# A change to a kernel

A Trainium2 kernel in raw Bass. Each change is traced through the code before it is run; then its result is given, and at the end why.

## The inputs

From the reference program:

~~~python
D_MODEL = 1024
BATCH = 1
SEQ = 1024
DEPTH = 1
GMLP_WIDTH = 512
GMLP_GROUPS = 8
GMLP_HEAD = GMLP_WIDTH // GMLP_GROUPS
CHUNK = 128
S5_WIDTH = 256
S5_GROUP_CH = 16
S5_GROUPS = S5_WIDTH // S5_GROUP_CH
S5_STATE = 64
P_TOTAL = 2 * GMLP_WIDTH + S5_WIDTH + 2 * D_MODEL
N_EXPERTS = 16
CAPACITY_FACTOR = 2
EXPERT_FF = 2048
EPS = 1e-6
HEAD_DIM = 128
HEADS_PER_GROUP = 4
DILATION_GROUPS = ((128, 1), (512, 4), (2048, 16))
N_GROUPS = 3
ATT_WIDTH = HEADS_PER_GROUP * HEAD_DIM
QKV_WIDTH = N_GROUPS * ATT_WIDTH
BAND_BLOCK = 128
LRU_WIDTH = D_MODEL
LRU_BLOCKS = 16
LRU_BLOCK_DIM = LRU_WIDTH // LRU_BLOCKS
CONV_WIDTH = 4
LRU_C = 8.0
N_BRANCHES = 2
NORM_EPS = 1e-6
NEG_INF = -1e30
SPLIT_SIZES = (QKV_WIDTH, QKV_WIDTH, QKV_WIDTH, ATT_WIDTH, LRU_WIDTH, LRU_WIDTH, N_BRANCHES * D_MODEL)
IN_WIDTH = 3 * QKV_WIDTH + ATT_WIDTH + 2 * LRU_WIDTH + N_BRANCHES * D_MODEL
_drawn_inputs = setup_inputs
def setup_inputs(seed=0):
    out = dict(first_inputs(seed))
    for name, value in second_inputs(seed + 1).items():
        if name != "x":
            out[name + "_2"] = value
    return out
def setup_inputs(seed=0):
    import zlib
    import numpy as np
    out = dict(_drawn_inputs(seed))
    spreads = {}
    factors = {'norm1_g': 3.227,
     'b_gate': 8.0,
     'gmlp_ln_g': 6.155,
     'gmlp_ln_b': 5.856,
     's5_lam_re': 200.0,
     's5_lam_im': 24.304,
     's5_log_dt': 79.424,
     's5_b_re': 149.784,
     's5_b_im': 140.304,
     's5_c_re': 172.504,
     's5_c_im': 107.4,
     's5_b_glu': 23.855,
     'norm2_g': 4.029,
     'final_g': 2.755,
     'b_mod_2': 4.299,
     'g_pre_2': 3.155,
     'conv_b_2': 6.723,
     'b_rg_2': 64.0,
     'b_ig_2': 64.0,
     'g_post_2': 11.455}
    for name, (base, spread) in spreads.items():
        noise = np.random.default_rng([zlib.crc32(name.encode()), seed]).standard_normal(out[name].shape)
        drawn = base * np.exp(spread * noise) if base else spread * noise
        out[name] = __import__('jax').numpy.asarray(drawn.astype(out[name].dtype))
    for name, factor in factors.items():
        out[name] = (out[name] * factor).astype(out[name].dtype)
    return out
~~~

## The kernel

This version passes the check below. Parts that the changes do not touch are left out, as marked.

~~~python
from contextlib import ExitStack
import concourse.bass as bass
from concourse import mybir
F32 = mybir.dt.float32
F32R = mybir.dt.float32r
U32 = mybir.dt.uint32
ALU = mybir.AluOpType
ACT = mybir.ActivationFunctionType
AX_X = mybir.AxisListType.X
P = 128
SEQ = 1024
DM = 1024
KD = DM // P
NT = SEQ // P
HALF = 512
# ... lines 16 to 23 left out
EPS = 1e-6
# ... lines 25 to 32 left out
I_MOD, I_GATEROW, I_ATT = 38, 54, 62
I_GATT, I_A2, I_LRU, I_B2, I_WO2, N_STREAM = 98, 102, 114, 130, 146, 154
SPLIT_TILES = [i for i in range(N_STREAM) if i >= I_MERGE and not I_MOD <= i < I_ATT]
SPLIT_TILES[SPLIT_TILES.index(I_WOUT):SPLIT_TILES.index(I_WOUT) + 4] = [I_WOUT + j for j in (0, 2, 3, 1)]
HIGH_ON_ACT = [i for i in SPLIT_TILES if I_WOUT <= i < I_MOD or i >= I_WO2]
def slot_of(i):
    if i < I_MERGE:
        return i % 8
    if i < I_WOUT:
        return (i - I_MERGE) % 4
    if i < I_MOD:
        return i - I_WOUT
    if i < I_ATT:
# ... lines 46 to 52 stand in the diff
    return max((j for j in range(i) if slot_of(j) == slot_of(i)), default=None)
WOUT_ORDER = [(tt, 0) for tt in range(4)] + [(tt, 1) for tt in range(4)] + [(tt, h) for tt in range(4, 8) for h in range(2)]
COLS = {}
for _name, _n in (("norm1", 8), ("norm2", 8), ("pre", 8), ("b_gate", 16), ("b_glu", 2), ("b_mod", 16),
# ... lines 57 to 59 left out
def last_fill_of_tile(i):
# ... lines 61 to 66 left out
    if i < I_WOUT:
        pair, o = divmod(i - I_MERGE, 5)
        f = 2 * pair
        return 0, (("GA", f, 1), ("GB", f, 1), ("A", f + 1, 1), ("GA", f + 1, 1), ("GB", f + 1, 1))[o]
    if i < I_MOD:
        return 0, ("wout",) + WOUT_ORDER[-1]
    if i < I_GATEROW:
        return 0, ("modcol", (i - I_MOD) // 4)
    if i < I_ATT:
        return 0, ("gaterow", (i - I_GATEROW) // 4)
    if i < I_GATT:
        g, o = divmod(i - I_ATT, 12)
# ... lines 79 to 107 left out
        self.number, self.engine, self.nth, self.count = {}, [], [], {}
# ... lines 109 to 113 left out
    def bank(self, key):
        return self.banks[self.number[key] % 8]
    def wait_full(self, eng, key):
        eng.wait_ge(self.full, self.number[key] + 1)
        return self.bank(key)
    def wait_drained(self, eng, key):
        n = self.number[key]
        eng.wait_ge(self.drained[self.engine[n]], self.nth[n])
    def wait_free(self, pe, key):
        n = self.number[key] - 8
        if n >= 0:
            pe.wait_ge(self.drained[self.engine[n]], self.nth[n])
        return self.bank(key)
# ... lines 127 to 154 left out
        for name, engine in (("GA", "act"), ("GB", "act"), ("A", "dve"), ("B", "dve")):
# ... lines 156 to 186 left out
        for tt in range(8):
# ... lines 188 to 193 left out
        for tt in range(8):
# ... lines 195 to 228 left out
def build_program(nc, a, out):
    with ExitStack() as ctx:
        def sem(name):
            return ctx.enter_context(nc.semaphore(name))
# ... lines 233 to 252 left out
        def at(offset, *dims):
            placed[0] += 1
            return place(f"buffer{placed[0]}", offset, dims, F32)
        def part(name, offset, *dims):
            return place(name, offset, dims, F32R)
        K = 1024
# ... lines 259 to 261 left out
        ring_lo = part("ring_lo", 0, 8, KD, P)
        ring_hi = part("ring_hi", 8 * K, 8, KD, P)
        hT_hi = part("hT_hi", 16 * K, KD, SEQ)
        hT_lo = part("hT_lo", 43584, KD, SEQ)
        bra_hi = part("bra_hi", 24 * K, 4, SEQ)
        bra_lo = part("bra_lo", 12 * K, 4, SEQ)
        merged_hi = part("merged_hi", 16 * K, KD, SEQ)
        merged_lo = part("merged_lo", 24 * K, KD, SEQ)
        slots_lo = part("slots_lo", 26 * K, NS, FF)
        slots_hi = part("slots_hi", 12 * K, NH, FF)
        heT_hi = part("heT_hi", 4 * K, 16, P)
        heT_lo = part("heT_lo", 6 * K, 16, P)
        xsT_hi = part("xsT_hi", 8 * K, KD, P)
        xsT_lo = part("xsT_lo", 9 * K, KD, P)
        hT2_hi = part("hT2_hi", 16 * K, KD, SEQ)
        hT2_lo = part("hT2_lo", 24 * K, KD, SEQ)
        att_hi = part("att_hi", 12 * K, HEADS, SEQ)
# ... lines 279 to 284 stand in the diff
        GATE = at(52176, 1024)
        small = at(51776, 400)
        ident = small[:, 0:0 + 128]
        cols = small[:, 128:128 + N_COLS]
# ... lines 289 to 294 stand in the diff
        silu_c = small[:, 308:308 + 8]
        r8 = small[:, 316:316 + 16]
        s5d = small[:, 332:332 + 16]
        lru_s = small[:, 348:348 + 8]
        lru_ns = small[:, 356:356 + 8]
        g_cur = small[:, 364:364 + 1]
        idx_gather = small[:, 366:366 + 1].bitcast(U32)
        idx_scatter = small[:, 367:367 + 1].bitcast(U32)
# ... lines 303 to 308 stand in the diff
        uT = at(12 * K, 4, SEQ)
        vn = at(8 * K, NT, GW)
        S_g = at(8 * K, SG, TS, 16)
# ... lines 312 to 397 left out
        merged2 = at(32 * K, KD, SEQ)
# ... lines 399 to 402 left out
        th = at(12 * K, 2, SEQ)
        ii = at(14 * K, 2, SEQ)
        yl = at(40 * K, 8, SEQ)
# ... lines 406 to 417 stand in the diff
        mix_loaded, upb_loaded = sem("mix_loaded"), sem("upb_loaded")
        ident_ready = sem("ident_ready")
        tile_high_ready, tile_high_by_act, tile_split = sem("tile_high_ready"), sem("tile_high_by_act"), sem("tile_split")
# ... lines 421 to 429 left out
        merged2_high_ready, merged2_split = sem("merged2_high_ready"), sem("merged2_split")
        o_stored = [sem(f"o_stored{i}") for i in range(3)]
        comb_loaded, comb_used = [sem(f"comb_loaded{i}") for i in range(4)], sem("comb_used")
        squares_done = sem("squares_done")
        msq_ready = sem("msq_ready")
        root_ready = sem("root_ready")
        xn_ready = sem("xn_ready")
        full1, full2 = sem("full1"), sem("full2")
        drained1 = {"act": sem("act_drained1"), "dve": sem("dve_drained1")}
        drained2 = {"act": sem("act_drained2"), "dve": sem("dve_drained2")}
# ... lines 440 to 469 left out
        merged2_ready = sem("merged2_ready")
        out_ready, out_stored = sem("out_ready"), sem("out_stored")
        b1 = Banks(psum, full1, drained1)
# ... lines 473 to 484 stand in the diff
            return 16 + 8 * h + 4 * (phase - 2) if phase in (2, 3) else 8 * phase + 4 * h
        block = ctx.enter_context(nc.Block())
        @block.sync
        def _(sp):
            for tt in range(NT):
                sp.dma_start(xin[:, tt, :], a["x"][tt * P:(tt + 1) * P, :]).then_inc(x_loaded[tt], 16)
            def load_tile(i):
                old = tile_before(i)
                if old is not None:
                    g, o = divmod(old - I_ATT, 12)
                    if I_ATT <= old < I_GATT and 8 <= o < 11:
                        sp.wait_ge(v_tile_used, 3 * g + o - 7)
# ... lines 497 to 503 stand in the diff
            sp.wait_ge(T_cleared, 2)
            for j in range(8):
                b1.wait_drained(sp, ("KT", j))
            for j in range(TS):
                rows = slice(j * 16, (j + 1) * 16)
                sp.dma_start(T[rows, :, j * 16:P], KT[0:16, 0, :, 0:P - 16 * j]).then_inc(T_filled, 16)
                sp.dma_start(Tb[rows, :, 0:16 * (j + 1)], KT[0:16, 1, :, 16 * (TS - 1 - j):P]).then_inc(T_filled, 16)
            for i in range(I_MERGE, I_WOUT + 4):
                load_tile(i)
            sp.wait_ge(merged_split, 12)
            for i in range(I_WOUT + 4, I_MOD):
                load_tile(i)
            sp.wait_ge(full1, b1.number[("GB", 7, 1)] + 1)
            for tt in range(NT):
                sp.dma_start(x2in[:, tt, :], a["x"][tt * P:(tt + 1) * P, :]).then_inc(x_loaded[tt], 16)
# ... lines 519 to 524 left out
            for i in range(I_MOD, I_ATT):
                load_tile(i)
# ... lines 527 to 561 left out
            for i in range(I_ATT, I_ATT + 4):
                load_tile(i)
            sp.wait_ge(ys_added, 16 * NE)
            for tt in range(NT):
                sp.dma_start(xin3[:, tt, :], xacc[tt * P:(tt + 1) * P, :]).then_inc(x_loaded[tt], 16)
# ... lines 567 to 569 left out
            for i in range(I_ATT + 4, I_A2):
                load_tile(i)
# ... lines 572 to 576 left out
                sp.dma_start(Oin[tt], od[:, tt * P:(tt + 1) * P, 0:GW].rearrange("g p e -> p g e")).then_inc(
                    comb_loaded[tt], 16)
            for i in range(I_A2, I_LRU + 4):
# ... lines 580 to 595 stand in the diff
            n = [0]
            def step(ins):
                n[0] += 1
                ins.then_inc(pool_step, 1)
                pool.wait_ge(pool_step, n[0])
            def split_tiles(first, end):
                for i in SPLIT_TILES:
                    if first <= i < end:
                        raw = wait_tile(pool, i)
# ... lines 605 to 614 stand in the diff
            step(nc.gpsimd.memset(ident, 0.0))
            nc.gpsimd.affine_select(out=ident, in_=ident, compare_op=ALU.not_equal, fill=1.0, base=0,
                                    pattern=[[-1, P]], channel_multiplier=1).then_inc(ident_ready, 1)
# ... lines 618 to 633 left out
            split_tiles(I_MERGE, I_WOUT + 4)
            b1.wait_full(pool, ("A", 7, 1))
            split_tiles(I_WOUT + 4, I_MOD)
            pool.wait_ge(full1, b1.number[("wout",) + WOUT_ORDER[-1]] + 1)
# ... lines 638 to 662 left out
            split_tiles(I_ATT, I_ATT + 4)
            b2.wait_full(pool, ("hT", 15))
            for m in (mask_cur, mask_prev):
                step(nc.gpsimd.memset(m, 0.0))
            nc.gpsimd.affine_select(out=mask_cur, in_=mask_cur, compare_op=ALU.is_ge, fill=NEG, base=0,
                                    pattern=[[-1, P]], channel_multiplier=1).then_inc(masks_ready, 1)
# ... lines 669 to 677 stand in the diff
            def feature_tile(b, key, w, rhsT, h, nk):
                bank = b.wait_free(pe, key)
                for k in range(nk):
                    last = mm(bank[:], w[:, k, :], rhsT[:, k, h * HALF:(h + 1) * HALF], start=(k == 0), stop=(k == nk - 1))
                return last.then_inc(b.full, 1)
            def three_passes(bank, lhs, rhs, first, last):
                mm(bank, lhs[0], rhs[0], start=first, stop=False)
                mm(bank, lhs[0], rhs[1], start=False, stop=False)
                return mm(bank, lhs[1], rhs[0], start=False, stop=last)
            def split_feature_tile(b, key, w, rhsT, h, nk):
                bank = b.wait_free(pe, key)
                hs = slice(h * HALF, (h + 1) * HALF)
                for k in range(nk):
                    last = three_passes(bank[:], (w[0][:, k, :], w[1][:, k, :]), (rhsT[0][:, k, hs], rhsT[1][:, k, hs]),
                                        k == 0, k == nk - 1)
                return last.then_inc(b.full, 1)
            def columns_product(b, name, rows_hi, rows_lo, first_tile, split_ready):
                waited = set()
                for tt, h in WOUT_ORDER:
                    if tt not in waited:
                        split_ready(tt)
                        waited.add(tt)
                    bank = b.wait_free(pe, (name, tt, h))
                    if tt == 0:
                        for i in range(4):
                            wait_split_tile(pe, first_tile + 4 * h + i)
                    ts_, ss = slice(tt * P, (tt + 1) * P), slice(4 * h, 4 * h + 4)
                    for k in range(KD):
                        last = three_passes(bank[:], (rows_hi[:, k, ts_], rows_lo[:, k, ts_]),
                                            (ring_hi[:, ss, k, :], ring_lo[:, ss, k, :]), k == 0, k == KD - 1)
                    last.then_inc(b.full, 1)
# ... lines 709 to 815 left out
            for n_ in range(NT):
                pe.wait_ge(vn_ready, n_ + 1)
                bank = b1.wait_free(pe, ("z", n_))
# ... lines 819 to 839 left out
                    split_feature_tile(b1, ("GB", f, h), wgb, hT_parts, h, KD)
# ... lines 841 to 850 left out
                    feature_tile(b1, ("B", f, h), upb[:, 2 * f:2 * f + 2, :], brB, h, 2)
# ... lines 852 to 902 left out
            with pe.Fori(0, NE) as e:
# ... lines 904 to 937 left out
                for q in range(8):
                    w = slot_ready(16 + q)
                    for s in range(2):
# ... lines 941 to 943 left out
                        for h in range(2):
                            cs = slice(s * DM + h * HALF, s * DM + (h + 1) * HALF)
# ... lines 946 to 953 left out
            for g in range(3):
# ... lines 955 to 968 left out
                        split_feature_tile(b2, ("K", g, 2 * f + h), w, hT_parts, h, KD)
                for k in range(KD):
# ... lines 971 to 973 left out
                    for tt in range(NT):
# ... lines 975 to 977 left out
                        if k == KD - 1:
                            last.then_inc(full2, 1)
                    if k % 2 == 1 and k < KD - 1:
                        last.then_inc(v_tile_used, 1)
                def scores(tt):
                    for w_ in range(1 + has_previous(g, tt)):
# ... lines 984 to 987 left out
                        last.then_inc(full2, 1)
# ... lines 989 to 993 left out
                for tt in range(NT):
# ... lines 995 to 998 left out
                    for w_ in range(nw):
# ... lines 1000 to 1002 left out
                        last.then_inc(full2, 1)
# ... lines 1004 to 1009 left out
                    last.then_inc(full2, 1)
            for kind, x, h in GATT_ORDER:
                if kind == "OT":
# ... lines 1013 to 1016 left out
                    last.then_inc(full2, 1)
# ... lines 1018 to 1021 left out
            for f in range(8):
                if 0 < f < 7:
                    w = wait_split_tile(pe, I_A2 + A2_TILES.index(("GA", f + 1)))
                    for h in range(2):
                        split_feature_tile(b2, ("GA", f + 1, h), w, hT_parts, h, KD)
                if f % 2 == 0:
                    wa = wait_split_tile(pe, I_A2 + A2_TILES.index(("A", f)))
# ... lines 1029 to 1034 left out
            for q in range(5):
# ... lines 1036 to 1049 left out
                if q < 4:
                    for c in (2 * q, 2 * q + 1):
                        pe.wait_ge(uc_ready, c + 1)
                        for h in range(2):
                            for name, j in (("lr", 0), ("li", 1)):
                                bank = b2.wait_free(pe, (name, c, h))
                                mm(bank[:], rgig[:, c, j, :], uc[:, c % 2, h * HALF:(h + 1) * HALF],
                                   start=True, stop=True).then_inc(full2, 1)
            for i, (name, f) in enumerate(B2_TILES):
                w = wait_split_tile(pe, I_B2 + i)
                if name == "GB":
                    for h in range(2):
                        split_feature_tile(b2, ("GB", f, h), w, hT_parts, h, KD)
                    continue
                if f == 0:
                    pe.wait_ge(yl_split, 8)
                for h in range(2):
                    bank = b2.wait_free(pe, ("B", f, h))
                    hs = slice(h * HALF, (h + 1) * HALF)
                    for k in range(KD):
# ... lines 1070 to 1077 stand in the diff
            n = [0]
            def step(ins):
                n[0] += 1
                ins.then_inc(act_step, 1)
                act.wait_ge(act_step, n[0])
            def norm_squares(phase, src, ready, halves=(0, 1)):
                for h in halves:
                    for tt in range(4 * h, 4 * h + 4):
                        ready(tt)
                        if phase or tt:
                            act.wait_ge(squares_done, before_squares(phase, h) + tt % 4)
                        fn(junk(phase), src[:, tt, :], ACT.Square, accum_out=ssum[:, tt:tt + 1]).then_inc(squares_done, 1)
                    act.wait_ge(msq_ready, before_squares(phase, h) // 4 + 1)
                    fn(root[:, 4 * h:4 * h + 4], msq[:, 4 * h:4 * h + 4], ACT.Sqrt).then_inc(root_ready, 1)
            def junk(phase):
                return at((37 * K, 40 * K, 14 * K, 14 * K, 48 * K)[phase], DM)
            def x_tile(phase):
                def ready(tt):
# ... lines 1096 to 1102 stand in the diff
                bank = b1.wait_full(act, ("hT", j))
                if j == 1:
                    act.wait_ge(consts_loaded, 32)
# ... lines 1106 to 1115 left out
            for j in range(4):
                bank = b1.wait_full(act, ("s", j))
                for jj in range(2):
                    last = fn(S_g[:, :, 2 * j + jj, :], bank[:, jj * 256:(jj + 1) * 256].rearrange("p (g c) -> p g c", g=SG),
                              ACT.Copy)
# ... lines 1121 to 1125 left out
            for j in range(8):
                bank = b1.wait_full(act, ("e", j))
                dst = (eI if j // 4 else eR)[:, 4 * (j % 4):4 * (j % 4) + 4, :]
                fn(dst.rearrange("p a b -> p (a b)"), bank[:], ACT.Copy).then_inc(drained1["act"], 1)
# ... lines 1130 to 1135 left out
            fn(bnsd, bnag[:, :, 1], ACT.Sqrt).then_inc(bns_ready, 1)
# ... lines 1137 to 1145 left out
            for j in range(16):
                h, k = j // 8, j % 8
                hs = slice(h * HALF, (h + 1) * HALF)
# ... lines 1149 to 1152 left out
                fn(hT_hi[:, k, hs], hT[:, k, hs], ACT.Copy).then_inc(hT_high_ready, 1)
# ... lines 1154 to 1158 left out
            for h in range(2):
                hs = slice(h * HALF, (h + 1) * HALF)
                for q in range(4):
                    act.wait_ge(bra_ready, 4 * (h + 1))
                    fn(bra_hi[:, q, hs], uT[:, q, hs], ACT.Copy).then_inc(bra_high_ready, 1)
# ... lines 1164 to 1173 left out
            b1.wait_full(act, ("B", 7, 1))
            for j in range(16):
                h, f = j // 8, j % 8
                hs = slice(h * HALF, (h + 1) * HALF)
                act.wait_ge(merged_ready, 15 + h)
                src = (merged_b if f // 4 else merged_a)[:, f % 4, hs]
                fn(merged_hi[:, f, hs], src, ACT.Copy).then_inc(merged_high_ready, 1)
# ... lines 1181 to 1185 left out
            for j in range(1, 16, 2):
                h, k = j // 8, j % 8
                bank = b1.wait_full(act, ("h2T", j))
                fn(h2T[:, k, h * HALF:(h + 1) * HALF], bank[:], ACT.Copy).then_inc(drained1["act"], 1)
# ... lines 1190 to 1194 left out
            nc.scalar.copy(root[:, 0:1], silu_c[:, 0:1]).then_inc(silu_c_ready, 1)
# ... lines 1196 to 1201 left out
            def slots_high(e, first, end, first_ones=False):
                for n_ in range(first, end):
                    act.wait_ge(slot_loaded[n_ % NS], e * (16 * 24 // NS) + 16 * (n_ // NS + 1))
                    if not first_ones:
                        act.wait_ge(slot_used, e * 24 + n_ - NH + 1)
                    fn(slots_hi[:, n_ % NH, :], slots[n_ % NS], ACT.Copy).then_inc(slot_high_ready, 1)
            b1.wait_drained(act, ("logitsT", 1))
            slots_high(0, 0, NH, first_ones=True)
            for h in range(2):
                bank = b1.wait_full(act, ("gaterow", h))
                fn(GATE[:, h * HALF:(h + 1) * HALF], bank[:], ACT.Copy).then_inc(drained1["act"], 1)
            def turned_rows_high(banks, done):
                for j in range(2):
                    fn(xsT_hi[:, 4 * j:4 * j + 4, :].rearrange("p a b -> p (a b)"), banks[j][:], ACT.Copy).then_inc(done, 1)
# ... lines 1216 to 1218 left out
            def expert(e, another):
# ... lines 1220 to 1224 left out
                for c in range(4):
                    act.wait_ge(heT_full, e * 4 + c + 1)
                    fn(heT_hi[:, 4 * c:4 * c + 4, :].rearrange("p a b -> p (a b)"), psum[c][:],
                       ACT.Copy).then_inc(heT_high_ready, 1)
# ... lines 1229 to 1248 left out
            for h in range(2):
                norm_squares(2, xin3, x_tile(3), (h,))
                norm_squares(3, xin3, xf_there, (h,))
                for j in range(8 * h, 8 * h + 8):
                    k = j % 8
                    hs = slice(h * HALF, (h + 1) * HALF)
                    if j % 2:
                        bank = b2.wait_full(act, ("hT", j))
                        fn(hT2[:, k, hs], bank[:], ACT.Identity, bias=shift[:, k:k + 1],
                           scale=scale[:, k:k + 1]).then_inc(drained2["act"], 1)
                    b2.wait_drained(act, ("hT", j))
                    fn(hT2_hi[:, k, hs], hT2[:, k, hs], ACT.Copy).then_inc(hT2_high_ready, 1)
            for g in range(3):
                r = ORDER[g]
                for j in range(8):
# ... lines 1264 to 1266 left out
                    fn(dst, bank[:].rearrange("p (l r) -> p r l", r=r), ACT.Copy).then_inc(drained2["act"], 1)
# ... lines 1268 to 1271 left out
                for tt in range(0, NT, 2):
                    bank = b2.wait_full(act, ("V", g, tt))
                    fn(V[:, tt, :], bank[:], ACT.Copy).then_inc(drained2["act"], 1)
                for tt in range(NT):
# ... lines 1276 to 1282 left out
                    for w_ in range(nw):
# ... lines 1284 to 1286 left out
                        fn(PTs[tt % 2][:, w_].rearrange("p a b -> p (a b)"), bank[:], ACT.Copy).then_inc(drained2["act"], 1)
                    bank = b2.wait_full(act, ("O", g, tt))
                    fn(Ost[i % 3][:, 0:GW], bank[:], ACT.Copy).then_inc(drained2["act"], 1)
# ... lines 1290 to 1297 left out
            def attention_high(tt):
                b2.wait_drained(act, ("OT", tt))
                fn(att_hi[:, :, tt * P:(tt + 1) * P], att[:, :, tt * P:(tt + 1) * P], ACT.Copy).then_inc(att_high_ready, 1)
            def gate(name, f, h, base):
                bank = b2.wait_full(act, (name, f, h))
                if f >= 2:
                    act.wait_ge(merged2_ready, base + 2 * (f - 2) + h + 1)
                fn(mt2[:, 2 * (f % 2) + h, :], bank[:], ACT.Sigmoid).then_inc(drained2["act"], 1)
            for i, (kind, x, h) in enumerate(GATT_ORDER):
# ... lines 1307 to 1310 left out
                if kind == "gatt":
                    bank = b2.wait_full(act, ("gatt", x, h))
                    fn(sga[:, x, h * HALF:(h + 1) * HALF], bank[:], ACT.Silu).then_inc(drained2["act"], 1)
# ... lines 1314 to 1329 left out
            for q in range(5):
                if q > 0:
                    for c in (2 * q - 2, 2 * q - 1):
                        for h in range(2):
                            bank = b2.wait_full(act, ("lg", c, h))
                            fn(yl[:, c, h * HALF:(h + 1) * HALF], bank[:], ACT.Silu).then_inc(drained2["act"], 1)
                if q == 4:
                    break
                for c in (2 * q, 2 * q + 1):
                    for h in range(2):
                        hs = slice(h * HALF, (h + 1) * HALF)
# ... lines 1341 to 1343 left out
                        fn(ra[:, c % 2, hs], bank[:], ACT.Sigmoid, bias=col("b_rg", c)).then_inc(drained2["act"], 1)
                        bank = b2.wait_full(act, ("li", c, h))
                        fn(ii[:, c % 2, hs], bank[:], ACT.Sigmoid, bias=col("b_ig", c)).then_inc(drained2["act"], 1)
# ... lines 1347 to 1352 left out
                for c in (2 * q, 2 * q + 1):
                    act.wait_ge(lru_to_act, c + 1)
                    fn(th[:, c % 2, :], th[:, c % 2, :], ACT.Sqrt).then_inc(act_to_lru, 1)
            act.wait_ge(yl_ready, 8)
            for c in range(8):
                fn(yl_hi[c // 4][:, c % 4, :], yl[:, c, :], ACT.Copy).then_inc(yl_high_ready, 1)
# ... lines 1359 to 1379 stand in the diff
            n = [0]
            def step(ins):
                n[0] += 1
                ins.then_inc(dve_step, 1)
                dve.wait_ge(dve_step, n[0])
            def norm_scale(phase, h):
                c = slice(4 * h, 4 * h + 4)
                dve.wait_ge(squares_done, before_squares(phase, h) + 4)
                v.tensor_scalar(msq[:, c], ssum[:, c], 1.0 / DM, EPS, ALU.mult, ALU.add).then_inc(msq_ready, 1)
                dve.wait_ge(root_ready, before_squares(phase, h) // 4 + 1)
                step(v.reciprocal(rinv[:, c], root[:, c]))
            for h in range(2):
                norm_scale(0, h)
                for tt in range(4 * h, 4 * h + 4):
                    v.tensor_scalar(xn[:, tt, :], xin[:, tt, :], rinv[:, tt:tt + 1], None, ALU.mult).then_inc(xn_ready, 1)
# ... lines 1395 to 1402 left out
            tt2, ts, stt = v.tensor_tensor, v.tensor_scalar, v.scalar_tensor_tensor
# ... lines 1404 to 1416 left out
            ts(M[9], M[9], 1.5707964, None, ALU.add).then_inc(s5_to_act, 1)
# ... lines 1418 to 1546 left out
            for d in range(2):
                dms = slice(8 * d, 8 * d + 8)
                cs, put = (slice(0, P - 1), slice(P - 2, None, -1)) if d else (slice(0, P), slice(1, P + 1))
# ... lines 1550 to 1566 left out
            def hT_low(h):
                for k in range(KD):
                    hs = slice(h * HALF, (h + 1) * HALF)
# ... lines 1570 to 1595 left out
            for h in range(2):
                hs = slice(h * HALF, (h + 1) * HALF)
# ... lines 1598 to 1604 left out
            for f in range(8):
                merged = merged_b if f // 4 else merged_a
                for h in range(2):
                    m_ = merged[:, f % 4, h * HALF:(h + 1) * HALF]
# ... lines 1609 to 1611 left out
                for h in range(2):
                    m_ = merged[:, f % 4, h * HALF:(h + 1) * HALF]
# ... lines 1614 to 1619 left out
            for j in range(16):
                h, f = j // 8, j % 8
                hs = slice(h * HALF, (h + 1) * HALF)
# ... lines 1623 to 1692 left out
            def expert(e, another):
# ... lines 1694 to 1696 left out
                for c in range(4):
# ... lines 1698 to 1702 left out
                    cs = slice(c * HALF, (c + 1) * HALF)
# ... lines 1704 to 1722 left out
            def hT2_low(j):
                h, k = j // 8, j % 8
                hs = slice(h * HALF, (h + 1) * HALF)
# ... lines 1726 to 1733 left out
            for h in range(2):
# ... lines 1735 to 1738 left out
                for tt in range(4 * h, 4 * h + 4):
                    ts(xn3[:, tt, :], xin3[:, tt, :], rinv[:, tt:tt + 1], None, ALU.mult).then_inc(xn_ready, 1)
# ... lines 1741 to 1743 left out
                for j in range(8 * h, 8 * h + 8):
                    k = j % 8
                    if j % 2 == 0:
                        bank = b2.wait_full(dve, ("hT", j))
                        ts(hT2[:, k, h * HALF:(h + 1) * HALF], bank[:], scale[:, k:k + 1], shift[:, k:k + 1], ALU.mult,
                           ALU.add).then_inc(drained2["dve"], 1)
# ... lines 1750 to 1755 left out
            for g in range(3):
# ... lines 1757 to 1764 left out
                for tt in range(1, NT, 2):
                    bank = b2.wait_full(dve, ("V", g, tt))
                    v.tensor_copy(V[:, tt, :], bank[:]).then_inc(drained2["dve"], 1)
                for tt in range(NT):
# ... lines 1769 to 1773 left out
                    for w_ in range(nw):
                        bank = b2.wait_full(dve, ("S", g, tt, w_))
                        mask = mask_prev if w_ else (mask_pair if g == 2 else mask_cur)
                        stt(SM[tt % 2][:, :, w_ * P:(w_ + 1) * P], bank[:].rearrange("p (h k) -> p h k", h=HEADS),
                            HEAD_DIM ** -0.5, mask.unsqueeze(1).to_broadcast([P, HEADS, P]), ALU.mult,
                            ALU.add).then_inc(drained2["dve"], 1)
# ... lines 1780 to 1784 left out
                    ts(nmax[:, tt % 2, :], row_max, -1.0, None, ALU.mult).then_inc(sm_ready, 1)
# ... lines 1786 to 1788 left out
            tt2(dm_, al[:, :, :, 0:4], mx_.unsqueeze(1).to_broadcast([P, 3, NT, HEADS]), ALU.subtract).then_inc(d_ready, 1)
# ... lines 1790 to 1802 left out
            def attention_low(tt):
                dve.wait_ge(att_high_ready, tt + 1)
                ts_ = slice(tt * P, (tt + 1) * P)
                tt2(att_lo[:, :, ts_], att[:, :, ts_], att_hi[:, :, ts_].bitcast(F32), ALU.subtract).then_inc(att_split, 1)
            combine(0)
            combine(1)
            for tt in range(NT):
# ... lines 1810 to 1813 left out
                ts_ = slice(tt * P, (tt + 1) * P)
                tt2(att[:, :, ts_], bank[:].rearrange("p (h t) -> p h t", h=HEADS), sga[:, :, ts_],
                    ALU.mult).then_inc(drained2["dve"], 1)
# ... lines 1817 to 1822 left out
            for f in range(8):
                for h in range(2):
                    bank = b2.wait_full(dve, ("A", f, h))
                    b2.wait_drained(dve, ("GA", f, h))
                    tt2(merged2[:, f, h * HALF:(h + 1) * HALF], bank[:], mt2[:, 2 * (f % 2) + h, :], ALU.mult).then_inc(
                        drained2["dve"], 1)
                    b2.wait_drained(dve, ("A", f, h))
                    dve.sem_inc(merged2_ready, 1)
# ... lines 1831 to 1848 left out
            ts(lru_s, L[3], -8.0, None, ALU.mult).then_inc(lru_s_ready, 1)
            def convolve(c):
# ... lines 1851 to 1853 left out
                for h in range(2):
                    bank = b2.wait_full(dve, ("lu", c, h))
                    v.tensor_copy(ubuf[:, 3:3 + HALF], bank[:]).then_inc(drained2["dve"], 1)
# ... lines 1857 to 1861 left out
                    if h == 0:
                        step(stt(o, ubuf[:, 0:HALF], tap(3), o, ALU.mult, ALU.add))
                        step(v.tensor_copy(ubuf[:, 0:3], ubuf[:, HALF:HALF + 3]))
                    else:
                        stt(o, ubuf[:, 0:HALF], tap(3), o, ALU.mult, ALU.add).then_inc(uc_ready, 1)
# ... lines 1867 to 1870 left out
            for q in range(4):
# ... lines 1872 to 1877 left out
                for c in pair:
# ... lines 1879 to 1882 left out
                    stt(th[:, c % 2], uc[:, c % 2], 1.0, th[:, c % 2], ALU.add, ALU.mult).then_inc(lru_to_act, 1)
# ... lines 1884 to 1886 left out
                    step(v.tensor_tensor_scan(th[:, c % 2], ra[:, c % 2], ii[:, c % 2], 0.0, ALU.mult, ALU.add))
            output(6)
            output(7)
# ... lines 1890 to 1895 stand in the diff
                    gate = mt2[:, 2 * (f % 2) + h, :]
                    bank = b2.wait_full(dve, ("B", f, h))
                    b2.wait_drained(dve, ("GB", f, h))
# ... lines 1899 to 1919 stand in the diff
    w_in, w_in2 = f["w_in"][0], f["w_in_2"][0]
    c = {}
    c["x"] = np.ascontiguousarray(f["x"][0])
# ... lines 1923 to 1926 left out
    v0, s0, ga0, gb0 = 4, 8, 10, 18
    upa, upb = tiles(f["w_up_a"][0]), tiles(f["w_up_b"][0])
    st = [wi[s0:s0 + 2], wi[0:4], wi[v0:v0 + 4]]
# ... lines 1930 to 2003 left out
~~~

## The check

Each version is built for the chip and then run in the instruction-level simulator with its race detector on. The run must end, and the outputs must be finite and agree with the reference within bounds. A version can fail by a data race, a semaphore race, a deadlock, NaN or inf, wrong values, a read of memory that it has not written, or a refusal by the build. The simulator fills memory that was never written with NaN and refuses most reads of bytes that still belong to an earlier tile.

## Change 1, to the kernel above

~~~diff
--- before.py
+++ after.py
@@ -46,7 +46,7 @@
         return (i - I_MOD) % 8
     if i < I_WO2:
         return (i - I_ATT) % 4
-    return i - I_WO2
+    return i - I_WO2 + 8 if i < I_WO2 + 4 else i - I_WO2 - 4
 def loads_in_slot(i):
     return sum(slot_of(j) == slot_of(i) for j in range(i + 1))
 def tile_before(i):
@@ -279,6 +279,8 @@
         att_lo = part("att_lo", 4 * K, HEADS, SEQ)
         yl_lo = part("yl_lo", 40 * K, 8, SEQ)
         yl_hi = [part("yl_hi0", 4 * K, 4, SEQ), part("yl_hi1", 12 * K, 4, SEQ)]
+        far_lo = part("far_lo", 24 * K, 4, KD, P)
+        far_hi = part("far_hi", 28 * K, 4, KD, P)
         merged2_hi = part("merged2_hi", 16 * K, KD, SEQ)
         merged2_lo = part("merged2_lo", 32 * K, KD, SEQ)
         psum = [ctx.enter_context(nc.psum_tensor(f"bank{i}", [P, HALF], F32)) for i in range(8)]
@@ -289,6 +291,7 @@
         shift = small[:, 260:260 + 8]
         scale = small[:, 268:268 + 8]
         ssum = small[:, 276:276 + 8]
+        osum = small[:, 368:368 + 16]
         msq = small[:, 284:284 + 8]
         root = small[:, 292:292 + 8]
         rinv = small[:, 300:300 + 8]
@@ -303,6 +306,7 @@
         def col(name, j):
             return cols[:, COLS[name][0] + j:COLS[name][0] + j + 1]
         ring = at(0, 8, KD, P)
+        far = at(24 * K, 4, KD, P)
         xin = at(16 * K, NT, DM)
         xn = at(24 * K, NT, DM)
         hT = at(43584, KD, SEQ)
@@ -406,12 +410,13 @@
         ubuf = at(50 * K, 3 + HALF)
         LT = 50 * K + 520
         xf4 = at(40 * K, NT, DM)
-        oS = at(24 * K, NT, DM)
+        oS = [at((4 if tt < 4 else 8) * K + tt * K, DM) for tt in range(NT)]
+        ojunk = at(48 * K, 2, HALF)
         xacc = nc.dram_tensor("xacc", [SEQ, DM], F32, kind="Internal").ap()
         h2d = nc.dram_tensor("h2d", [SEQ, DM], F32, kind="Internal").ap()
         xfd = nc.dram_tensor("xfd", [SEQ, DM], F32, kind="Internal").ap()
         od = nc.dram_tensor("od", [3, SEQ, OST], F32, kind="Internal").ap()
-        tile_loaded = [sem(f"tile_loaded{i}") for i in range(8)]
+        tile_loaded = [sem(f"tile_loaded{i}") for i in range(12)]
         x_loaded = [sem(f"x_loaded{i}") for i in range(NT)]
         consts_loaded = sem("consts_loaded")
         s5_loaded = sem("s5_loaded")
@@ -473,12 +478,18 @@
         list_fills_1(b1)
         b2 = Banks(psum, full2, drained2)
         list_fills_2(b2)
+        def raw_tile(i):
+            return ring[:, slot_of(i)] if slot_of(i) < 8 else far[:, slot_of(i) - 8]
+        def high_tile(i):
+            return ring_hi[:, slot_of(i)] if slot_of(i) < 8 else far_hi[:, slot_of(i) - 8]
+        def low_tile(i):
+            return ring_lo[:, slot_of(i)] if slot_of(i) < 8 else far_lo[:, slot_of(i) - 8]
         def wait_tile(eng, i):
             eng.wait_ge(tile_loaded[slot_of(i)], 16 * loads_in_slot(i))
-            return ring[:, slot_of(i)]
+            return raw_tile(i)
         def wait_split_tile(pe, i):
             pe.wait_ge(tile_split, SPLIT_TILES.index(i) + 1)
-            return ring_hi[:, slot_of(i)], ring_lo[:, slot_of(i)]
+            return high_tile(i), low_tile(i)
         def tokens(view, g):
             return view.rearrange("p (l r) -> p r l", r=ORDER[g])
         def before_squares(phase, h):
@@ -497,7 +508,7 @@
                     else:
                         b, key = last_fill_of_tile(old)
                         sp.wait_ge((b1, b2)[b].full, (b1, b2)[b].number[key] + 1)
-                sp.dma_start(ring[:, slot_of(i)].rearrange("p k n -> p (k n)"), a["wstream"][i]).then_inc(
+                sp.dma_start(raw_tile(i).rearrange("p k n -> p (k n)"), a["wstream"][i]).then_inc(
                     tile_loaded[slot_of(i)], 16)
             for i in range(I_MERGE):
                 load_tile(i)
@@ -580,16 +591,17 @@
                 load_tile(i)
             sp.wait_ge(merged2_ready, 16)
             sp.dma_start(rgig.rearrange("p a b c -> p (a b c)"), a["rgig"]).then_inc(rgig_loaded, 16)
-            for i in range(I_LRU + 4, I_WO2 + 4):
+            for i in range(I_LRU + 4, I_WO2):
+                load_tile(i)
+            b2.wait_full(sp, ("GB", 7, 1))
+            for i in range(I_WO2, N_STREAM):
                 load_tile(i)
             b2.wait_full(sp, ("B", 7, 1))
-            for i in range(I_WO2 + 4, N_STREAM):
-                load_tile(i)
             for tt in range(NT):
                 sp.dma_start(xf4[:, tt, :], xfd[tt * P:(tt + 1) * P, :]).then_inc(x_loaded[tt], 16)
             for tt in range(NT):
                 sp.wait_ge(out_ready, tt + 1)
-                sp.dma_start(out[tt * P:(tt + 1) * P, :], oS[:, tt, :]).then_inc(out_stored, 16)
+                sp.dma_start(out[tt * P:(tt + 1) * P, :], oS[tt]).then_inc(out_stored, 16)
             sp.wait_ge(out_stored, 16 * NT)
         @block.gpsimd
         def _(pool):
@@ -605,10 +617,10 @@
                         if i in HIGH_ON_ACT:
                             pool.wait_ge(tile_high_by_act, HIGH_ON_ACT.index(i) + 1)
                         else:
-                            nc.gpsimd.tensor_copy(ring_hi[:, slot_of(i)], raw).then_inc(tile_high_ready, 1)
+                            nc.gpsimd.tensor_copy(high_tile(i), raw).then_inc(tile_high_ready, 1)
                             before = SPLIT_TILES[:SPLIT_TILES.index(i) + 1]
                             pool.wait_ge(tile_high_ready, sum(j not in HIGH_ON_ACT for j in before))
-                        nc.gpsimd.tensor_tensor(ring_lo[:, slot_of(i)], raw, ring_hi[:, slot_of(i)].bitcast(F32),
+                        nc.gpsimd.tensor_tensor(low_tile(i), raw, high_tile(i).bitcast(F32),
                                                 ALU.subtract).then_inc(tile_split, 1)
             pool.dma_start(cols, a["cols"]).then_inc(consts_loaded, 16)
             pool.dma_start(s5d, a["s5d"]).then_inc(consts_loaded, 16)
@@ -669,9 +681,7 @@
             nc.gpsimd.affine_select(out=mask_prev, in_=mask_prev, compare_op=ALU.is_ge, fill=NEG, base=0,
                                     pattern=[[1, P]], channel_multiplier=-1).then_inc(masks_ready, 1)
             nc.gpsimd.iota(parity, pattern=[[1, P]], base=0, channel_multiplier=1).then_inc(masks_ready, 1)
-            split_tiles(I_ATT + 4, I_WO2 + 4)
-            b2.wait_full(pool, ("B", 7, 1))
-            split_tiles(I_WO2 + 4, N_STREAM)
+            split_tiles(I_ATT + 4, N_STREAM)
         @block.tensor
         def _(pe):
             mm, turn = nc.tensor.matmul, nc.tensor.transpose
@@ -1070,8 +1080,19 @@
                         last = three_passes(bank[:], (w[0][:, k, :], w[1][:, k, :]),
                                             (yl_hi[k // 4][:, k % 4, hs], yl_lo[:, k, hs]), k == 0, k == KD - 1)
                     last.then_inc(full2, 1)
-            columns_product(b2, "wo", merged2_hi, merged2_lo, I_WO2,
-                            lambda tt: pe.wait_ge(merged2_split, 8 * (tt // 4 + 1)))
+            for n_, (tt, h) in enumerate(WOUT_ORDER):
+                bank = b2.wait_free(pe, ("wo", tt, h))
+                if tt == 0:
+                    for i in range(4):
+                        wait_split_tile(pe, I_WO2 + 4 * h + i)
+                w = (ring_hi[:, 0:4], ring_lo[:, 0:4]) if h else (far_hi, far_lo)
+                ts_ = slice(tt * P, (tt + 1) * P)
+                for k in range(KD):
+                    if tt % 4 == 0 and h == 0:
+                        pe.wait_ge(merged2_split, 2 * k + tt // 4 + 1)
+                    last = three_passes(bank[:], (merged2_hi[:, k, ts_], merged2_lo[:, k, ts_]),
+                                        (w[0][:, :, k, :], w[1][:, :, k, :]), k == 0, k == KD - 1)
+                last.then_inc(full2, 1)
         @block.scalar
         def _(act):
             fn = nc.scalar.activation
@@ -1096,7 +1117,7 @@
                     act.wait_ge(x_loaded[tt], 16 * phase)
                 return ready
             def tile_high(i):
-                fn(ring_hi[:, slot_of(i)], wait_tile(act, i), ACT.Copy).then_inc(tile_high_by_act, 1)
+                fn(high_tile(i), wait_tile(act, i), ACT.Copy).then_inc(tile_high_by_act, 1)
             norm_squares(0, xin, x_tile(1))
             for j in range(1, 16, 2):
                 h, k = j // 8, j % 8
@@ -1359,21 +1380,26 @@
             for f in range(8):
                 for h in range(2):
                     gate("GB", f, h, 16)
-            for i in range(I_WO2, I_WO2 + 3):
+            def merged2_high(f):
+                for h in range(2):
+                    hs = slice(h * HALF, (h + 1) * HALF)
+                    act.wait_ge(merged2_ready, 16 + 2 * f + h + 1)
+                    fn(merged2_hi[:, f, hs], merged2[:, f, hs], ACT.Copy).then_inc(merged2_high_ready, 1)
+            for f in range(4):
+                merged2_high(f)
+            for i in range(I_WO2, I_WO2 + 4):
                 tile_high(i)
-            b2.wait_full(act, ("B", 7, 1))
-            for j in range(16):
-                h, f = j // 8, j % 8
-                hs = slice(h * HALF, (h + 1) * HALF)
-                act.wait_ge(merged2_ready, 31 + h)
-                fn(merged2_hi[:, f, hs], merged2[:, f, hs], ACT.Copy).then_inc(merged2_high_ready, 1)
-                if j == 7:
-                    tile_high(I_WO2 + 3)
+            for f in range(4, 8):
+                merged2_high(f)
             for i in range(I_WO2 + 4, N_STREAM):
                 tile_high(i)
-            def o_there(tt):
-                b2.wait_drained(act, ("wo", tt, 1))
-            norm_squares(4, oS, o_there)
+            for n_, (tt, c) in enumerate(WOUT_ORDER):
+                bank = b2.wait_full(act, ("wo", tt, c))
+                act.wait_ge(squares_done, 32 + n_)
+                fn(ojunk[:, c], bank[:], ACT.Square, accum_out=osum[:, 2 * tt + c:2 * tt + c + 1]).then_inc(squares_done, 1)
+                if c:
+                    act.wait_ge(msq_ready, 8 + tt + 1)
+                    fn(root[:, tt:tt + 1], msq[:, tt:tt + 1], ACT.Sqrt).then_inc(root_ready, 1)
         @block.vector
         def _(dve):
             v = nc.vector
@@ -1890,6 +1916,12 @@
             for c in range(8):
                 dve.wait_ge(yl_high_ready, c + 1)
                 tt2(yl_lo[:, c, :], yl[:, c, :], yl_hi[c // 4][:, c % 4, :].bitcast(F32), ALU.subtract).then_inc(yl_split, 1)
+            def merged2_low(f):
+                for h in range(2):
+                    hs = slice(h * HALF, (h + 1) * HALF)
+                    dve.wait_ge(merged2_high_ready, 2 * f + h + 1)
+                    tt2(merged2_lo[:, f, hs], merged2[:, f, hs], merged2_hi[:, f, hs].bitcast(F32),
+                        ALU.subtract).then_inc(merged2_split, 1)
             for f in range(8):
                 for h in range(2):
                     m_ = merged2[:, f, h * HALF:(h + 1) * HALF]
@@ -1899,21 +1931,23 @@
                     tt2(gate, bank[:], gate, ALU.mult).then_inc(drained2["dve"], 1)
                     b2.wait_drained(dve, ("B", f, h))
                     tt2(m_, m_, gate, ALU.add).then_inc(merged2_ready, 1)
-            for j in range(16):
-                h, f = j // 8, j % 8
-                hs = slice(h * HALF, (h + 1) * HALF)
-                dve.wait_ge(merged2_high_ready, j + 1)
-                tt2(merged2_lo[:, f, hs], merged2[:, f, hs], merged2_hi[:, f, hs].bitcast(F32),
-                    ALU.subtract).then_inc(merged2_split, 1)
-            for g in range(2):
-                for tt, c in WOUT_ORDER[8 * g:8 * g + 8]:
-                    bank = b2.wait_full(dve, ("wo", tt, c))
-                    v.tensor_copy(oS[:, tt, c * HALF:(c + 1) * HALF], bank[:]).then_inc(drained2["dve"], 1)
-                norm_scale(4, g)
-                for tt in range(4 * g, 4 * g + 4):
-                    step(stt(oS[:, tt, :], oS[:, tt, :], rinv[:, tt:tt + 1], GATE, ALU.mult, ALU.mult))
-                    dve.wait_ge(x_loaded[tt], 64)
-                    tt2(oS[:, tt, :], oS[:, tt, :], xf4[:, tt, :], ALU.add).then_inc(out_ready, 1)
+                for done in {5: (0, 1, 2, 3), 6: (4, 5, 6), 7: (7,)}.get(f, ()):
+                    merged2_low(done)
+            for n_, (tt, c) in enumerate(WOUT_ORDER):
+                cs = slice(c * HALF, (c + 1) * HALF)
+                bank = b2.bank(("wo", tt, c))
+                dve.wait_ge(squares_done, 32 + n_ + 1)
+                tt2(oS[tt][:, cs], bank[:], GATE[:, cs], ALU.mult).then_inc(drained2["dve"], 1)
+                s0, s1, m_ = osum[:, 2 * tt:2 * tt + 1], osum[:, 2 * tt + 1:2 * tt + 2], msq[:, tt:tt + 1]
+                if c == 0:
+                    step(ts(m_, s0, 1.0 / DM, EPS, ALU.mult, ALU.add))
+                    continue
+                stt(m_, s1, 1.0 / DM, m_, ALU.mult, ALU.add).then_inc(msq_ready, 1)
+                dve.wait_ge(root_ready, 8 + tt + 1)
+                step(v.reciprocal(rinv[:, tt:tt + 1], root[:, tt:tt + 1]))
+                dve.wait_ge(x_loaded[tt], 64)
+                b2.wait_drained(dve, ("wo", tt, 1))
+                stt(oS[tt], oS[tt], rinv[:, tt:tt + 1], xf4[:, tt, :], ALU.mult, ALU.add).then_inc(out_ready, 1)
 def _layouts(inputs):
     import numpy as np
     f = {k: np.asarray(v) for k, v in inputs.items()}
~~~

### Trace

1. The diff, in order.
   - `slot_of`: the first four WO2 tiles go to slots 8..11, the last four to 0..3.
   - New views `far_lo` 24K, `far_hi` 28K and raw `far` 24K; `osum` at `small[:, 368:384]`.
   - `oS` becomes eight [P,1024] buffers at 4K..8K and 12K..16K; `ojunk` at 48K. `tile_loaded` has 12 semaphores.
   - `raw_tile`, `high_tile` and `low_tile` choose ring or far in SP, Pool, ACT and PE.
   - SP waits ("GB",7,1) before the WO2 loads and ("B",7,1) before the `xf4` loads. Pool loses its ("B",7,1) wait.
   - PE: `columns_product` for "wo" becomes a loop that waits `merged2_split` per k.
   - ACT: `merged2_high` per f, tile copies between, then squares read from PSUM.
   - DVE: `merged2_low` inside the B loop, then a new output tail.

2. Slots and loads. Slots of 142..145 are (i-62)%4 = 0..3. WO2 tiles 146..149 take 8..11, and 150..153 take `i - I_WO2 - 4` = 0..3. For slot 8, `tile_before` returns None, and `loads_in_slot` gives 1, so the wait is 16. For tile 150 the old tile is 142, and `load_tile` waits for that tile's last fill in `full`. ACT copies to `ring_hi` only after `wait_tile`, hence after that fill. PE reads `ring_hi[:, 0:4]` for h = 1 and far for h = 0, in agreement.

3. Can the far load overwrite live data? far spans 24K..28K, the first half of `hT2_lo` (24K + 8·1024). Its PE readers in this phase are the GB products. SP issues the load after `b2.wait_full(sp, ("GB", 7, 1))`, and the Trainium skill's TensorE page states that matmuls complete in program order. The order in `B2_TILES` is left out, while ACT's gate takes GB in ascending f. `far_hi` 28K is written by ACT after the load and lies in the same dead region. `far_lo` replaces raw in place, after ACT's copy has counted `tile_high_by_act`. Closed.

4. Does early `merged2_hi` (16K..24K) hit `hT2_hi`? ACT runs all 16 `gate("GB", f, h, 16)` calls first, each with `wait_full`, so every GB fill is complete. The B products read `yl_hi` at 4K and 12K, `yl_lo` at 40K and ring slots 0..3 at 0..4K and 8K..12K. None meets 16K..32K.

5. Is there a cycle between ACT and DVE? After f = 5 DVE has raised `merged2_ready` to 16+12 = 28, then waits `merged2_high_ready` up to 8.
   - ACT's last gate needs 16 + 2·5 + 1 + 1 = 28, which is met. It then copies f = 0..3 with waits 17..24. That gives 8.
   - ACT then copies tiles 146..149; their loads need only GB 7,1. At f = 6 DVE has 30 and needs `merged2_high_ready` 14. ACT's f = 6 copy waits 16+12+2 = 30.
   - At f = 7 DVE has 32 and ACT's last copy waits 32. The copies of tiles 150..153 come afterwards, so they hold nothing back.
   - Could PE fail to reach GB7 because DVE is held at f = 5? `wait_free` concerns the fill eight earlier, four tiles back; DVE has drained B up to f = 5 by then. Nothing printed closes a loop; the exact tile order is left out.

6. In-place `merged2_lo` at 32K over `merged2`: DVE waits for 2f+h+1, and ACT counts in the same (f, h) order. Each low therefore follows its own high copy, and the adds into that part of `merged2` finished earlier.

7. PE's waits. At (0,0), k = 0 waits 1 and k = 7 waits 15. At (4,0), k = 7 waits 16. DVE's count is 2f+h+1, so half 0 of k arrives at 2k+1 and half 1 at 2k+2. tt 1..3 and h = 1 follow the first in order, so they are covered. `WOUT_ORDER` reaches (0,1) before (4,0), and its tile waits run at tt = 0. Operand shapes: `w[0][:, :, k, :]` is [P,4,128], 512 columns, one bank.

8. Split counts. Pool walks `SPLIT_TILES`; for tile 146, `HIGH_ON_ACT.index` is 8, so it waits 9. ACT copies 146..149 and then 150..153, in that order. The removed Pool wait had guarded slots 4..7 against `yl_hi`; those slots are no longer used here, and the slots 0..3 loads wait for their own fills.

9. The tail's semaphores. Phases 0..3 give `squares_done` 32; `before_squares(3,1)` = 28, so `msq_ready` and `root_ready` stand at 8.
   - n_ = 0 (0,0): ACT waits 32, squares the bank, count 33. DVE waits 33 and multiplies bank by `GATE`.
   - n_ = 4 (0,1): ACT count 37; DVE forms `msq`, raising `msq_ready` to 9; ACT waits 9, raises `root_ready` to 9; DVE waits 9.
   - n_ = 15 (7,1): count 48, `msq_ready` 16, `root_ready` 16. The c = 1 entries come in tt order 0..7, so tt+1 is right.
   DVE's wait on ACT's square keeps the two readers of one bank apart, and `full2` precedes both. `wait_free` holds PE until DVE's drain increment. The PSUM page calls read-against-read a collision too, and the `squares_done` wait orders that pair.

10. Arithmetic and hazards. Squares come from the ungated bank; `m_` is s0/1024 + EPS, then + s1/1024. The result is bank·GATE·rinv + x, the same product in another order. `m_` from c = 0 is held by `step`, `rinv` by `step`, and both halves of `oS[tt]` by `wait_drained(... ("wo", tt, 1))`, since the drains share one ordered counter. The VectorE page warns that same-engine read-after-write needs a wait; each one here has it. Each op has at most one PSUM input.

11. Placement. `oS` 4K..8K and 12K..16K held `yl_hi`, last read by B, before any "wo" fill. Ring slots 0..3, their highs at 8K..12K, far and `far_hi` 24K..32K, `merged2_hi` 16K..24K and `merged2_lo` 32K..40K stay live and do not meet it. `xf4` 40K..48K is loaded after ("B",7,1), when `yl_lo` is dead. `ojunk` takes the range that `junk(4)` had. `osum` ends at 384 of 400, above `idx_scatter` at 367; a hidden alias in the left-out views cannot be checked. `GATE` ends at 53200 words, unchanged. `out_ready` rises once per tt, and SP stores in that order. Four semaphores are added; the total cannot be formed.

12. No printed line leads to a fault. The riskiest access is the tile DMA into `far` over `hT2_lo`, closed by `b2.wait_full(sp, ("GB", 7, 1))`; second is the interleaving of step 5, closed by the counts 28, 30 and 32. The forecast is that it passes, with a race through the left-out tile order or a hidden alias as the remaining doubt.

Verdict before the run: it passes the check (chance of passing: 82 in 100).

### Result

The version passed the check. It also gave the right result on a Trainium2 chip.

## Why change 1 passed

A near version failed with a data race:

~~~text
PsumBankConflict: PSUM bank conflict (core 0): Activation READ(bank6) and the earlier DVE READ(bank6) both use PSUM bank 6, partitions 0-31, and nothing orders them: the earlier instruction is DVE instruction #1607 and engine Activation is only synchronized with DVE instructions through #1605.
Prior Instruction I-14098 : DVE TensorTensor wait:S[full2]>=327 out=[dt.float32@buffer121_set:[[1024, 128], [1, 512]]] in=[dt.float32@bank6_set:[[512, 128], [1, 512]], dt.float32@buffer1_set:[[1024, 128], [1, 512]]] op=AluOpType.mult  update:S[dve_drained2]++1
[cut]
~~~

From that version to this one:

~~~diff
--- before.py
+++ after.py
@@ -1083,6 +1083,4 @@
             for n_, (tt, h) in enumerate(WOUT_ORDER):
                 bank = b2.wait_free(pe, ("wo", tt, h))
-                if n_ >= 8:
-                    pe.wait_ge(squares_done, 32 + n_ - 7)
                 if tt == 0:
                     for i in range(4):
@@ -1936,9 +1934,9 @@
                 for done in {5: (0, 1, 2, 3), 6: (4, 5, 6), 7: (7,)}.get(f, ()):
                     merged2_low(done)
-            for tt, c in WOUT_ORDER:
+            for n_, (tt, c) in enumerate(WOUT_ORDER):
                 cs = slice(c * HALF, (c + 1) * HALF)
-                bank = b2.wait_full(dve, ("wo", tt, c))
+                bank = b2.bank(("wo", tt, c))
+                dve.wait_ge(squares_done, 32 + n_ + 1)
                 tt2(oS[tt][:, cs], bank[:], GATE[:, cs], ALU.mult).then_inc(drained2["dve"], 1)
-                dve.wait_ge(squares_done, 32 + WOUT_ORDER.index((tt, c)) + 1)
                 s0, s1, m_ = osum[:, 2 * tt:2 * tt + 1], osum[:, 2 * tt + 1:2 * tt + 2], msq[:, tt:tt + 1]
                 if c == 0:
~~~

The place most easily broken is the new output tail, where ACT and DVE both read each "wo" bank. ACT squares it in `fn(ojunk[:, c], bank[:], ACT.Square, ...)`, and DVE multiplies the same bank by `GATE`. The PSUM skill page counts two engines reading one bank and quadrant at once as a collision, so both being reads does not excuse them.

The line that keeps them apart is `dve.wait_ge(squares_done, 32 + n_ + 1)`, placed before `tt2(oS[tt][:, cs], bank[:], GATE[:, cs], ALU.mult)`. ACT's square for fill n_ raises the count to 33 + n_, so DVE reads only after it. That wait also stands in for the missing `wait_full`, since ACT's own `wait_full` came first.

In the near version DVE waited only `wait_full` (the message shows `full2`>=327) and read at once; its `squares_done` wait stood after the multiply. Nothing ordered the two reads, and the message names that pair on bank6.

The near version's PE wait `32 + n_ - 7` could also go: DVE's drain now follows ACT's square, so `wait_free` covers both readers.

The rule comes from the message and the PSUM skill page. The pass on the chip is reported.

The trace in hindsight. Step 9 decided it: it set DVE's `squares_done` wait before the bank read and named read against read as a collision. It also gave `wait_free` as what holds PE. Its counts recount correctly: 33, 37, 48, and 9 and 16 for `msq_ready`.

Step 12 ranked the `far` load as riskiest; the near version's fault lay in step 9's pair instead, which is a matter of ranking, not a false statement.



Steps 3 and 5 rested on the left-out order of `B2_TILES`, and step 11 on left-out views. The pass settles, for this program, the doubts about a cycle and about a hidden alias.

To carry over. When an evacuation is split so that two engines read the same PSUM bank, check that one engine's read waits on the other's completion before it starts, and that the drain count the next fill waits on follows both reads.
